# A change to a kernel

A Trainium2 kernel in Tile. Each change is traced through the code before it is run; then its result is given, and at the end why.

## The inputs

From the reference program:

~~~python
D_MODEL = 1024
BATCH = 1
SEQ = 512
DEPTH = 4
GRID_W = 64
CTX_LEN = 256
N_MIXERS = 3
HEAD_DIM = 64
WA_HEADS = D_MODEL // HEAD_DIM
WA_KV_HEADS = WA_HEADS // 4
WA_GROUP = WA_HEADS // WA_KV_HEADS
WINDOW = 128
BLOCK = 128
DA_HEADS = D_MODEL // (2 * HEAD_DIM)
D_FF = 128 * ((8 * D_MODEL // 3 + 127) // 128)
CONV_W = 3
ROPE_BASE = 10000.0
EPS = 1e-6
F32 = jnp.float32
kernel_name = "hybrid_interleaved_dit_trunk"
_drawn_inputs = setup_inputs
def setup_inputs(seed: int = 0) -> dict:
    key = jax.random.key(seed)
    ks = iter(jax.random.split(key, 256))
    def nrm(shape, scale):
        return jax.random.normal(next(ks), shape, F32) * scale
    def gain(n):
        return 1.0 + nrm((n,), 0.02)
    D = D_MODEL
    p = {}
    p["x"] = nrm((BATCH, SEQ, D), 1.0)
    p["c"] = nrm((BATCH, D), 1.0)
    p["ctx"] = nrm((BATCH, CTX_LEN, D), 1.0)
    p["c_ctx"] = nrm((D,), 1.0)
    for i in range(DEPTH):
        kind = i % N_MIXERS
        pre = "l%d_" % i
        p[pre + "ada_w"] = nrm((D, 6 * D), 0.5 * D ** -0.5)
        p[pre + "ada_b"] = nrm((6 * D,), 0.02)
        p[pre + "norm1"] = gain(D)
        p[pre + "norm2"] = gain(D)
        if kind == 0:
            p[pre + "sc_in"] = nrm((D, 3 * D), D ** -0.5)
            p[pre + "sc_conv"] = nrm((CONV_W, D), CONV_W ** -0.5)
            p[pre + "sc_out"] = nrm((D, D), D ** -0.5)
        elif kind == 1:
            p[pre + "wa_qkv"] = nrm((D, (WA_HEADS + 2 * WA_KV_HEADS) * HEAD_DIM), D ** -0.5)
            p[pre + "wa_qnorm"] = gain(HEAD_DIM)
            p[pre + "wa_knorm"] = gain(HEAD_DIM)
            p[pre + "wa_sink"] = nrm((WA_HEADS,), 0.5)
            p[pre + "wa_out"] = nrm((WA_HEADS * HEAD_DIM, D), (WA_HEADS * HEAD_DIM) ** -0.5)
        else:
            p[pre + "da_qkv"] = nrm((D, 3 * D), D ** -0.5)
            p[pre + "da_qnorm"] = gain(HEAD_DIM)
            p[pre + "da_knorm"] = gain(HEAD_DIM)
            p[pre + "da_lq1"] = nrm((HEAD_DIM,), 0.1)
            p[pre + "da_lk1"] = nrm((HEAD_DIM,), 0.1)
            p[pre + "da_lq2"] = nrm((HEAD_DIM,), 0.1)
            p[pre + "da_lk2"] = nrm((HEAD_DIM,), 0.1)
            p[pre + "da_subln"] = gain(2 * HEAD_DIM)
            p[pre + "da_out"] = nrm((D, D), D ** -0.5)
        p[pre + "ffn_up"] = nrm((D, 2 * D_FF), D ** -0.5)
        p[pre + "ffn_conv_w"] = nrm((CONV_W, D_FF), CONV_W ** -0.5)
        p[pre + "ffn_conv_b"] = nrm((D_FF,), 0.02)
        p[pre + "ffn_down"] = nrm((D_FF, D), D_FF ** -0.5)
    return p
def setup_inputs(seed=0):
    import zlib
    import numpy as np
    out = dict(_drawn_inputs(seed))
    spreads = {}
    factors = {'l0_norm1': 3.896,
     'l0_norm2': 8.0,
     'l0_ffn_conv_b': 8.0,
     'l1_ada_b': 2.936,
     'l1_norm1': 8.0,
     'l1_norm2': 8.0,
     'l1_wa_qnorm': 8.0,
     'l1_wa_knorm': 8.0,
     'l1_wa_sink': 8.0,
     'l1_ffn_conv_b': 24.05,
     'l2_norm1': 30.78,
     'l2_norm2': 22.522,
     'l2_da_qnorm': 39.249,
     'l2_da_knorm': 45.543,
     'l2_da_lq1': 16.773,
     'l2_da_lk1': 3.392,
     'l2_da_lq2': 64.0,
     'l2_da_lk2': 5.394,
     'l2_da_subln': 64.0,
     'l2_ffn_conv_b': 32.589,
     'l3_norm1': 5.43,
     'l3_norm2': 64.0,
     'l3_ffn_conv_b': 64.0}
    for name, (base, spread) in spreads.items():
        noise = np.random.default_rng([zlib.crc32(name.encode()), seed]).standard_normal(out[name].shape)
        drawn = base * np.exp(spread * noise) if base else spread * noise
        out[name] = jnp.asarray(drawn.astype(out[name].dtype))
    for name, factor in factors.items():
        out[name] = (out[name] * factor).astype(out[name].dtype)
    return out
~~~

## The kernel

This version passes the check below. Parts that the changes do not touch are left out, as marked.

~~~python
import math
from contextlib import ExitStack
import concourse.bass as bass
import concourse.tile as tile
from concourse import mybir
from concourse.masks import make_identity
F32 = mybir.dt.float32
F32R = mybir.dt.float32r
AF = mybir.ActivationFunctionType
ALU = mybir.AluOpType
AX = mybir.AxisListType
PSUM = bass.MemoryType.PSUM
P = 128
D = 1024
KC = D // P
SEQ = 512
CTX = 256
TOK = SEQ + CTX
D_FF = 2816
NF = D_FF // P
DEPTH = 4
HD = 64
EPS = 1e-6
LAM_INIT = 0.8 - 0.6 * math.exp(-0.3 * 2)
LAT = (0, SEQ, 0)
H0, H1 = (0, SEQ // 2, 0), (0, SEQ // 2, SEQ // 2)
CTXS = (1, CTX, 0)
REGIONS = (CTXS, LAT)
OFF = {0: 0, 1: SEQ}
def parts_of(regions):
    return [q for r in regions for q in ((H0, H1) if r is LAT else (r,))]
GRP = 2
class Trunk:
    def __init__(self, tc, A, out, stop=None):
        self.tc, self.nc, self.A, self.out, self.stop = tc, tc.nc, A, out, stop
        self.xside = "left"
    def plan_weights(self):
        A = self.A
# ... lines 39 to 76 left out
    def _fetch(self):
        i = len(self.wraw)
        raw = self.wpool.tile([P, D], F32, name=f"wr{i}", tag="wr", bufs=self.WR)
        self.nc.sync.dma_start(raw, self.wplan[i])
        self.wraw.append(raw)
    def _split(self):
        i = len(self.wready)
        raw = self.wraw[i]
        hi = self.wpool.tile([P, D], F32R, name=f"wh{i}", tag="wh", bufs=self.WS)
        lo = self.wpool.tile([P, D], F32R, name=f"wl{i}", tag="wl", bufs=self.WS)
        self.nc.scalar.copy(hi, raw)
        self.nc.vector.tensor_tensor(lo, raw, hi.bitcast(F32), ALU.subtract)
        self.wready.append((hi, lo))
        self.wraw[i] = None
    def get_w(self, src):
        i = self.wpos
        while len(self.wraw) < min(len(self.wplan), i + self.LR):
            self._fetch()
        while len(self.wready) < min(len(self.wplan), i + self.LA + 1):
            self._split()
        assert self.wplan[i] is src or repr(self.wplan[i]) == repr(src)
        self.wpos += 1
        r = self.wready[i]
        self.wready[i] = None
        return r
    def ps(self, name):
        return self.pp.tile([P, 1024], F32, name=name, tag="ps", bufs=2)
    def pb(self, name):
        return self.pp.tile([P, 512], F32, name=name, tag="pb", bufs=4)
    def pt(self, name):
        return self.pp.tile([P, 512], F32, name=name, tag="pb", bufs=4)
    def small(self, n, name):
        return self.cp.tile([P, n], F32, name=name, tag=f"sm{n}", bufs=8)
    def ntmp(self, name, dt=F32):
        return self.cp.tile([P, SEQ], dt, name=name, tag="nt", bufs=4)
    def mm3(self, ps, wh, wl, xh, xl, first, last):
        mm = self.nc.tensor.matmul
        mm(ps, wh, xh, start=first, stop=False)
        mm(ps, wh, xl, start=False, stop=False)
        mm(ps, wl, xh, start=False, stop=last)
    def tr(self, out, x):
        self.nc.tensor.transpose(out.bitcast(F32R), x, self.identr)
    def rstd(self, v, src, n, width):
        nc = self.nc
        nc.vector.tensor_scalar(v, src, 1.0 / width, EPS, ALU.mult, ALU.add)
        r = self.small(n, "rstd")
        nc.gpsimd.tensor_tensor(r, v, self.mhalf[:, :n], ALU.pow)
        return r
    def bcast_cols(self, ps, r, n):
        for t in range(n):
            self.nc.tensor.matmul(ps[:, t * P:(t + 1) * P], r[:, t:t + 1].to_broadcast([P, P]), self.ident,
                                  start=True, stop=True)
    def setup(self, es):
        tc, nc, A = self.tc, self.nc, self.A
        self.cp = cp = es.enter_context(tc.tile_pool(name="const", bufs=1))
        self.pp = es.enter_context(tc.tile_pool(name="psum", bufs=1, space=PSUM))
        self.WR, self.WS = 3, 5
        self.wpool = es.enter_context(tc.tile_pool(name="w", bufs=1))
        pk = cp.tile([P, self.A["pack"].shape[1]], F32, name="pack")
        nc.sync.dma_start(pk, self.A["pack"])
        pos = 0
        def take(*dims):
            nonlocal pos
            n = math.prod(dims)
            v = pk[:, pos:pos + n]
            pos += n
            if len(dims) == 2:
                return v.rearrange("p (a b) -> p a b", b=dims[1])
            return v
        craw = take(KC, 2)
        self.cpair = cp.tile([P, KC, 2], F32, name="csilu")
        nc.scalar.activation(self.cpair, craw, AF.Silu)
        self.ident = cp.tile([P, P], F32, name="ident")
        make_identity(nc, self.ident)
        self.identr = cp.tile([P, P], F32R, name="identr")
        nc.vector.tensor_copy(self.identr, self.ident)
        self.ones = cp.tile([P, P], F32, name="ones")
        nc.gpsimd.memset(self.ones, 1.0)
        self.mhalf = cp.tile([P, 8], F32, name="mhalf")
# ... lines 156 to 165 left out
        for l in range(DEPTH):
            for s in ((0, 1) if l < 3 else (0,)):
                self.mods[l, s] = cp.tile([P, 6, KC], F32, name=f"mod{l}_{s}")
        hL = [cp.tile([P, SEQ], F32, name=f"hL{k}") for k in range(KC)]
        self.hC2 = [cp.tile([P, 2, CTX], F32, name=f"hC{k}") for k in range(KC // 2)]
        hC = [self.hC2[k // 2][:, k % 2, :] for k in range(KC)]
        self.h = {0: hL, 1: hC}
    def load_h(self):
        for k in range(KC):
            self.nc.sync.dma_start(self.h[1][k], self.A["ctx"][k])
        for k in range(KC):
            self.nc.sync.dma_start(self.h[0][k], self.A["x"][k])
    def ada_vecs(self, l, m):
        return (0, 1) if l < 2 or (l == 2 and m < 2) else (0,)
    def ada_first(self, m):
        nc = self.nc
        acc = self.ps(f"adaf{m}")
        for k in range(KC):
            raw = self.wpool.tile([P, D], F32, name=f"adaf{m}_{k}", tag="wr", bufs=self.WR)
            nc.sync.dma_start(raw, self.A["l0_ada_w"][k, m])
            for j in (0, 512):
                nc.tensor.matmul(acc[0:2, j:j + 512], self.cpair[:, k, :], raw[:, j:j + 512], start=k == 0, stop=k == KC - 1)
        yield
        row = self.adap.tile([2, D], F32, name=f"adar{m}", tag="acc0", bufs=2)
        nc.vector.tensor_copy(row, acc[0:2, :])
        pst = self.pb(f"adat{m}")[:, :2 * KC]
        for j in range(KC):
            nc.tensor.transpose(pst[:, 2 * j:2 * j + 2], row[:, j * P:(j + 1) * P], self.ident[0:2, 0:2])
        pv = pst.rearrange("p (k v) -> p v k", v=2)
        for v in (0, 1):
            nc.vector.tensor_tensor(self.mods[0, v][:, m, :], pv[:, v, :], self.ada_b[0][:, m, :], ALU.add)
        yield
    def ada_mod(self, l, m):
        nc = self.nc
        vecs = self.ada_vecs(l, m)
        acc = {v: self.adap.tile([P, D], F32, name=f"acc{l}_{m}_{v}", tag=f"acc{v}", bufs=2 - v) for v in vecs}
        for k in range(KC):
            raw = self.wpool.tile([P, D], F32, name=f"adaw{l}_{m}_{k}", tag="wr", bufs=self.WR)
            nc.sync.dma_start(raw, self.A[f"l{l}_ada_w"][k, m])
            for v in vecs:
                c = self.cpair[:, k, v:v + 1]
                if k == 0:
                    nc.scalar.activation(acc[v], raw, AF.Copy, scale=c)
                else:
                    nc.vector.scalar_tensor_tensor(acc[v], raw, c, acc[v], ALU.mult, ALU.add)
            yield
        for v in vecs:
            nc.gpsimd.partition_all_reduce(acc[v], acc[v], P, bass.bass_isa.ReduceOp.add)
            i = (l * 6 + m) * 2 + v
            nc.gpsimd.dma_start(self.arow[i:i + 1, :], acc[v][0:1, :])
            col = self.small(KC, "acol")
            nc.gpsimd.dma_start(col, self.arow[i].rearrange("(k p) -> p k", p=P))
            nc.vector.tensor_tensor(self.mods[l, v][:, m, :], col, self.ada_b[l][:, m, :], ALU.add)
        yield
    def ada_run(self, which):
        for l, m in which:
            yield from self.ada_mod(l, m)
    def tick(self, n):
        for _ in range(n):
            if next(self.ada, "end") == "end":
                break
    def norm_steps(self, l, s, second):
# ... lines 228 to 231 left out
        mod = self.mods[l, sid]
        g = (self.g2 if second else self.g1)[l]
        base = 3 if second else 0
        gsc = self.small(KC, "gsc")
        nc.vector.scalar_tensor_tensor(gsc, mod[:, base + 1, :], 1.0, g, ALU.add, ALU.mult)
        acc = self.ntmp("nacc")[:, :T]
        for k in range(KC):
            if k == 0:
                nc.scalar.activation(acc, h[0], AF.Square)
            else:
                sq = self.ntmp("nsq")[:, :T]
                nc.scalar.activation(sq, h[k], AF.Square)
                nc.gpsimd.tensor_tensor(acc, acc, sq, ALU.add)
            yield
        yield
        yield
        nt = T // P
        pst = self.pt("nps")
        for t in range(nt):
            nc.tensor.matmul(pst[:, t * P:(t + 1) * P], acc[:, t * P:(t + 1) * P], self.ones, start=True, stop=True)
        v = self.small(nt, "nv")
        r = self.rstd(v, pst.rearrange("p (t q) -> p t q", q=P)[:, :nt, 0], nt, D)
        yield
        yield
        rb = pst[:, T:2 * T]
        self.bcast_cols(rb, r, nt)
        yield
        xs = []
        self.xn_next[s] = xs
        for k in range(KC):
            t1 = self.cp.tile([P, T], F32, name="nt1", tag="n1", bufs=3)
            nc.vector.scalar_tensor_tensor(t1, h[k], gsc[:, k:k + 1], rb, ALU.mult, ALU.mult)
            hi = xp.tile([P, T], F32R, name=f"xh{sid}_{off}_{k}", tag=f"xh{sid}", bufs=KC * (2 - sid))
            lo = xp.tile([P, T], F32R, name=f"xl{sid}_{off}_{k}", tag=f"xl{sid}", bufs=KC * (2 - sid))
            sh = mod[:, base, k:k + 1]
            nc.scalar.activation(hi, t1, AF.Identity, bias=sh)
            nc.vector.scalar_tensor_tensor(lo, t1, sh, hi.bitcast(F32), ALU.add, ALU.subtract)
            xs.append((hi, lo))
            if k % 2:
                yield
    def project(self, src, xn, regions, name):
        wh, wl = self.get_w(src)
        ps = self.ps(name)
        for s in parts_of(regions):
            sid, T, off = s
            o = ps[:, OFF[sid] + off:OFF[sid] + off + T]
            for k in range(KC):
                xh, xl = xn[s][k]
                w = slice(k * P, (k + 1) * P)
                self.mm3(o, wh[:, w], wl[:, w], xh, xl, k == 0, k == KC - 1)
        return ps
    def down_steps(self, units, ws, gate, parts, pools):
        nc = self.nc
        n = 0
        for part in parts:
            for oc in range(KC):
                for sid, T, off in part:
                    ps = pools[n % len(pools)]("pd")[:, :T]
                    n += 1
                    for i, u in enumerate(units):
                        xh, xl = [v[:, off:off + T] for v in u[sid]]
                        w = slice(oc * P, (oc + 1) * P)
                        self.mm3(ps, ws[i][0][:, w], ws[i][1][:, w], xh, xl, i == 0, i == len(units) - 1)
                    hk = self.h[sid][oc][:, off:off + T]
                    nc.vector.scalar_tensor_tensor(hk, ps, gate[sid][:, oc:oc + 1], hk, ALU.mult, ALU.add)
                    yield
    def down(self, units, rows, gate, streams, split=False):
        ws = [self.get_w(r) for r in rows]
        if split:
            self.boundary(units, ws, gate, parts_of(streams))
            return
        for _ in self.down_steps(units, ws, gate, [list(streams)], (self.pt, self.pb)):
            pass
    def begin(self, s):
        if self.next is None or s not in parts_of(self.next[1]):
            return iter(())
        if self.xn_next is None:
            self.close_x()
            self.open_x()
            self.xn_next = {}
        return self.norm_steps(self.next[0], s, self.next[2])
    def boundary(self, units, ws, gate, parts, before=()):
        prev = list(before)
        for s in parts:
            nrm = self.begin(s)
            for _ in self.down_steps(units, ws, gate, [[s]], (self.pt, self.pb)):
                next(nrm, None)
                for g in prev:
                    next(g, None)
            for g in prev:
                for _ in g:
                    pass
            prev = [nrm]
        for _ in prev[0]:
            pass
    def fill(self, n):
        while n and self.filler:
            if next(self.filler[0], self) is self:
                self.filler.pop(0)
            else:
                n -= 1
    def pads(self, y, streams):
        self.gp = []
        for i in range(2):
            g = y.tile([P, TOK + 4], F32, name=f"gp{i}")
            for col in (0, SEQ + 1, TOK + 2):
                self.nc.gpsimd.memset(g[:, col:col + 1], 0.0)
            self.gp.append(g)
    def taps(self, y, gp, w, b, n):
        nc = self.nc
        t = y.tile([P, TOK + 2], F32, name="cv", tag="cv", bufs=3)[:, :n]
        if b is None:
            nc.vector.tensor_scalar(t, gp[:, 1:1 + n], w[:, 1:2], 1.0, ALU.mult, ALU.mult)
        else:
            nc.vector.tensor_scalar(t, gp[:, 1:1 + n], w[:, 1:2], b, ALU.mult, ALU.add)
        nc.vector.scalar_tensor_tensor(t, gp[:, 0:n], w[:, 0:1], t, ALU.mult, ALU.add)
        nc.vector.scalar_tensor_tensor(t, gp[:, 2:2 + n], w[:, 2:3], t, ALU.mult, ALU.add)
        return t
    def unit(self, y, t, ps, streams):
        nc = self.nc
        W = sum(T for _, T, _ in streams)
        m = y.tile([P, TOK], F32, name="fm", tag="fm", bufs=2)
        for sid, T, _ in streams:
# ... lines 355 to 357 left out
        hi = y.tile([P, TOK], F32R, name="mh", tag="mh", bufs=2 * GRP)
        lo = y.tile([P, TOK], F32R, name="ml", tag="ml", bufs=2 * GRP)
        nc.scalar.copy(hi[:, :W], m[:, :W])
        nc.vector.tensor_tensor(lo[:, :W], m[:, :W], hi[:, :W].bitcast(F32), ALU.subtract)
        return {sid: (hi[:, OFF[sid]:OFF[sid] + T], lo[:, OFF[sid]:OFF[sid] + T]) for sid, T, _ in streams}
    def span(self, streams):
        return TOK + 1 if len(streams) == 2 else SEQ
    def pairs(self, n, up, rows, gate, streams, ticks):
        prev = None
        for g in range(n // GRP + 1):
            cur = None
            if g < n // GRP:
                fs = list(range(g * GRP, g * GRP + GRP))
                us = []
                for f in fs:
                    us.append(up(f))
                    if f < n - GRP:
                        self.tick(ticks)
                cur = (us, [rows[f] for f in fs])
            if prev is not None:
                self.down(*prev, gate, streams, split=(g == n // GRP))
            prev = cur
    def ffn(self, l, xn, streams, y, ticks=0):
        nc, A = self.nc, self.A
        n = self.span(streams)
        def up(f):
            gp = self.gp[f % 2]
            pg = self.project(A[f"l{l}_ffn_up"][NF + f], xn, streams, "pg")
            for sid, T, _ in streams:
                o = OFF[sid]
                nc.scalar.copy(gp[:, o + sid + 1:o + sid + 1 + T], pg[:, o:o + T])
            t = self.taps(y, gp, self.fcw[l][:, f, :], self.fcb[l][:, f:f + 1], n)
            nc.scalar.activation(t, t, AF.Silu)
            pa = self.project(A[f"l{l}_ffn_up"][f], xn, streams, "pa")
            return self.unit(y, t, pa, streams)
        gate = {sid: self.mods[l, sid][:, 5, :] for sid, _, _ in streams}
        self.pairs(NF, up, A[f"l{l}_ffn_down"], gate, streams, ticks)
    def conv_mixer(self, l, xn, streams, y, ticks=0):
        nc, A = self.nc, self.A
        n = self.span(streams)
        W = sum(T for _, T, _ in streams)
        win = A[f"l{l}_sc_in"]
        def up(c):
            gp = self.gp[c % 2]
            pc = self.project(win[KC + c], xn, streams, "pc")
            cs = y.tile([P, TOK], F32, name="cs", tag="fm", bufs=2)
            nc.scalar.copy(cs[:, :W], pc[:, :W])
            ph = self.project(win[2 * KC + c], xn, streams, "ph")
            for sid, T, _ in streams:
                o = OFF[sid]
                nc.vector.tensor_tensor(gp[:, o + sid + 1:o + sid + 1 + T], cs[:, o:o + T], ph[:, o:o + T], ALU.mult)
            t = self.taps(y, gp, self.scw[l][:, c, :], None, n)
            pb = self.project(win[c], xn, streams, "pb")
            return self.unit(y, t, pb, streams)
        gate = {sid: self.mods[l, sid][:, 2, :] for sid, _, _ in streams}
        self.pairs(KC, up, A[f"l{l}_sc_out"], gate, streams, ticks)
    def rope_tables(self, l, kind, yt):
        nc, A = self.nc, self.A
        cosf = yt.tile([P, SEQ // P, HD], F32, name=f"cos{l}", tag="pt", bufs=self.PT)
        nc.sync.dma_start(cosf, A["cos"])
        sinf = yt.tile([P, SEQ // P, HD], F32, name=f"sin{l}", tag="pt", bufs=self.PT)
        nc.sync.dma_start(sinf, A["sin"])
        gains = yt.tile([P, 2, 2, HD], F32, name=f"gain{l}")
        nc.sync.dma_start(gains, A[f"l{l}_gain"])
        tabs = {}
        for which, sc in (("q", HD ** -0.5), ("k", 1.0)):
# ... lines 424 to 426 left out
            gc = yt.tile([P, SEQ // P, HD], F32, name=f"gc{l}{which}")
            gs = yt.tile([P, SEQ // P, HD], F32, name=f"gs{l}{which}")
# ... lines 429 to 433 left out
    def qk_post(self, ps, n, tab, tt, out, y):
        nc = self.nc
        gain, gc, gs = tab
        sq = y.tile([P, 512], F32, name="pq", tag="pt", bufs=self.PT)[:, :n * HD]
# ... lines 438 to 441 left out
        t0 = y.tile([P, 512], F32, name="pt0", tag="pt", bufs=self.PT)[:, :n * HD]
# ... lines 443 to 445 left out
        o3 = out.rearrange("p (h d) -> p h d", d=HD)
        if tt is None:
            nc.vector.tensor_tensor(o3, t0.rearrange("p (h d) -> p h d", d=HD), gain[:, None, :].to_broadcast(sh3), ALU.mult)
            return
        u = y.tile([P, 512], F32, name="pu", tag="pt", bufs=self.PT)[:, :n * HD]
        nc.vector.tensor_tensor(u.rearrange("p (h d) -> p h d", d=HD), t0.rearrange("p (h d) -> p h d", d=HD),
                                gc[:, tt, None, :].to_broadcast(sh3), ALU.mult)
        w = y.tile([P, 512], F32, name="pw", tag="pt", bufs=self.PT)[:, :n * HD]
# ... lines 454 to 460 left out
    def tok_x(self, xn, tt):
        s, o = ((H0, H1, CTXS)[tt // 2], tt % 2 * P)
        return [(xh[:, o:o + P], xl[:, o:o + P]) for xh, xl in xn[s]]
    def tok_project(self, srcs, xn, tts, post):
        ws = [self.get_w(s) for s in srcs]
        for i, tt in enumerate(tts):
# ... lines 467 to 477 left out
    def window_gqa(self, xn):
        nc, A = self.nc, self.A
        yc = self.tc.tile_pool(name="y1", bufs=1, side=self.yside)
        y = yc.__enter__()
        NT = TOK // P
        self.PT = 3
        ytc = self.tc.tile_pool(name="yt1", bufs=1, side=self.yside)
# ... lines 485 to 487 left out
        nsink = y.tile([P, 16], F32, name="nsink")
        nc.vector.tensor_scalar(nsink, sink, -1.0, None, ALU.mult)
        identr = self.identr
        kT1 = {0: y.tile([P, 4, SEQ], F32R, name="kT1L"), 1: y.tile([P, 4, CTX], F32R, name="kT1C")}
        kT2 = {0: y.tile([P, 2, SEQ], F32R, name="kT2L"), 1: y.tile([P, 2, CTX], F32R, name="kT2C")}
        vh = [y.tile([P, 256], F32R, name=f"vh{t}") for t in range(NT)]
        vl = [y.tile([P, 256], F32R, name=f"vl{t}") for t in range(NT)]
        qraw = [y.tile([P, D], F32, name=f"qraw{t}") for t in range(NT)]
        def rope_tt(tt):
            return tt if tt < SEQ // P else None
        def post_kv(tt, ps):
            nc.scalar.copy(vh[tt], ps[:, 256:512])
            nc.vector.tensor_tensor(vl[tt], ps[:, 256:512], vh[tt].bitcast(F32), ALU.subtract)
            kr = yt.tile([P, 512], F32, name="kr", tag="pt", bufs=self.PT)[:, :256]
            self.qk_post(ps[:, 0:256], 4, tabs["k"], rope_tt(tt), kr, yt)
            ks = yt.tile([P, 4, 2, HD], F32R, name="ks", tag="pt", bufs=self.PT)
            kl = yt.tile([P, 512], F32R, name="kl", tag="pt", bufs=self.PT)[:, :256]
# ... lines 505 to 518 left out
            def post_q(tt, ps, grp=grp):
                self.qk_post(ps, 8, tabs["q"], rope_tt(tt), qraw[tt][:, grp * 512:(grp + 1) * 512], yt)
# ... lines 521 to 523 left out
        mc = self.tc.tile_pool(name="mid", bufs=1, side=self.xside)
        mp = mc.__enter__()
        xb = self.open_x()
        maskf = xb.tile([P, 384], F32, name="maskf", tag="P", bufs=8)
# ... lines 528 to 532 left out
        mask = xb.tile([P, 384], F32R, name="mask")
        nc.vector.tensor_copy(mask, maskf)
        def pre(j, tt):
            half = j % 2
            qs = xb.tile([P, 4, 2, HD], F32R, name="qs", tag="qs", bufs=1)
            q3 = qraw[tt][:, j * 256:(j + 1) * 256].rearrange("p (h d) -> p h d", d=HD)
            nc.scalar.copy(qs[:, :, half, :], q3)
            nc.vector.tensor_tensor(qs[:, :, 1 - half, :], q3, qs[:, :, half, :].bitcast(F32), ALU.subtract)
            pt = self.pb("pqt")
            for i in range(4):
                self.tr(pt[:, i * P:(i + 1) * P], qs[:, i].rearrange("p a d -> p (a d)"))
            qT = xb.tile([P, 4, P], F32R, name="qT", tag="qT", bufs=2)
            nc.scalar.copy(qT, pt.rearrange("p (i t) -> p i t", i=4))
            return qT
        def keys_of(tt):
            if tt >= SEQ // P:
                return [4, 5], 0, 0
            b0, b1 = max(0, tt - 1), min(SEQ // P - 1, tt + 1)
            return list(range(b0, b1 + 1)) + [4, 5], b0, (b1 - b0 + 1) * P
        def scores(j, tt, qT, plist):
            hs = slice((j % 2) * HD, (j % 2) * HD + HD)
            keys, b0, nl = keys_of(tt)
            nk = nl + CTX
            lo0 = 512 - nl
            nm = self.small(4, "nm")
            sums = self.small(4, "sums")
            for i in range(4):
                s = self.ps("psS")
                if nl:
                    o = s[:, lo0:512]
                    m0 = (b0 - (tt - 1)) * P
                    nc.tensor.matmul(o, identr, mask[:, m0:m0 + nl], start=True, stop=False)
                    nc.tensor.matmul(o, qT[:, i, :], kT1[0][:, j, b0 * P:b0 * P + nl], start=False, stop=False)
                    nc.tensor.matmul(o, qT[hs, i, :], kT2[0][hs, j // 2, b0 * P:b0 * P + nl], start=False, stop=True)
                o = s[:, 512:768]
                nc.tensor.matmul(o, qT[:, i, :], kT1[1][:, j, :], start=True, stop=False)
                nc.tensor.matmul(o, qT[hs, i, :], kT2[1][hs, j // 2, :], start=False, stop=True)
                sv = s[:, lo0:lo0 + nk]
                hd = 4 * j + i
                nc.vector.tensor_reduce(nm[:, i:i + 1], sv, axis=AX.X, op=ALU.max, negate=True)
                nc.vector.tensor_tensor(nm[:, i:i + 1], nm[:, i:i + 1], nsink[:, hd:hd + 1], ALU.min)
                p = xb.tile([P, 640], F32, name="pP", tag="P", bufs=8)[:, :nk]
                nc.scalar.activation(p, sv, AF.Exp, bias=nm[:, i:i + 1], accum_out=sums[:, i:i + 1])
                plist.append(p)
                yield
            es = self.small(4, "es")
            nc.vector.tensor_tensor(es, nm, sink[:, 4 * j:4 * j + 4], ALU.add)
            nc.scalar.activation(es, es, AF.Exp)
            nc.vector.tensor_tensor(sums, sums, es, ALU.add)
            rs = self.small(4, "rs")
            nc.vector.reciprocal(rs, sums)
            for i in range(4):
                nc.gpsimd.tensor_scalar(plist[i], plist[i], rs[:, i:i + 1], 1.0, ALU.mult, ALU.mult)
        def values(j, tt, plist, mid):
            half = j % 2
            hs = slice(half * HD, half * HD + HD)
            keys, b0, nl = keys_of(tt)
            po = self.pb("pO")
            vs = slice((j // 2) * P, (j // 2) * P + P)
            for n, kt in enumerate(keys):
                pT = self.pt("pPT")
                for i in range(4):
                    nc.tensor.transpose(pT[:, i * P:(i + 1) * P], plist[i][:, n * P:(n + 1) * P], self.ident)
                th, tl = self.ntmp("pTh", F32R), self.ntmp("pTl", F32R)
                nc.scalar.copy(th, pT)
                nc.vector.tensor_tensor(tl, pT, th.bitcast(F32), ALU.subtract)
                self.mm3(po, vh[kt][:, vs], vl[kt][:, vs], th, tl, n == 0, n == len(keys) - 1)
                yield
            mh, ml = mid
            o = tt * P if nl else tt * P - SEQ
            pv = po[hs].rearrange("p (c t) -> p c t", c=4)
            nc.scalar.copy(mh[hs, :, o:o + P], pv)
            nc.vector.tensor_tensor(ml[hs, :, o:o + P], pv, mh[hs, :, o:o + P].bitcast(F32), ALU.subtract)
        gate = {sid: self.mods[1, sid][:, 2, :] for sid, _, _ in REGIONS}
        units = []
        for pr in range(2):
            for s, ts in ((CTXS, (4, 5)), (LAT, (0, 1, 2, 3))):
                units += [(pr, s, tt, 2 * pr + e, tt == ts[0] and e == 0, tt == ts[-1] and e == 1) for tt in ts for e in (0, 1)]
        mids, ws, qTs, pls = {}, {}, {}, {}
        for u in range(2):
            qTs[u] = pre(units[u][3], units[u][2])
        def start(u):
            pls[u] = []
            return scores(units[u][3], units[u][2], qTs.pop(u), pls[u])
        for _ in start(0):
            pass
        for u, (pr, s, tt, j, first, last) in enumerate(units):
            if first:
                mids[pr, s] = [mp.tile([P, 4, s[1]], F32R, name=f"m{x}{s[0]}", tag=f"m{x}{s[0]}", bufs=1 + s[0]) for x in "hl"]
            run = [values(j, tt, pls.pop(u), mids[pr, s])]
            if u + 1 < len(units):
                run.insert(0, start(u + 1))
            n = 0
            while run:
                run = [g for g in run if next(g, self) is not self]
                n += 1
                if n == 2 and u + 2 < len(units):
                    qTs[u + 2] = pre(units[u + 2][3], units[u + 2][2])
                self.fill(1)
            if last:
                if s is CTXS:
                    ws[pr] = [self.get_w(A["l1_wa_out"][pr * 4 + c]) for c in range(4)]
                mh, ml = mids[pr, s]
                us = [{s[0]: (mh[:, c, :], ml[:, c, :])} for c in range(4)]
                if u + 1 < len(units):
                    self.filler.append(self.down_steps(us, ws[pr], gate, [[s]], (self.pb,)))
        self.fill(1000)
        self.close_x()
        yc.__exit__(None, None, None)
        self.xside = self.yside
        nrm = self.begin(CTXS)
        for _ in range(KC):
            next(nrm, None)
        self.boundary(us, ws[1], gate, (H0, H1), [nrm])
        mc.__exit__(None, None, None)
    def diff_attn(self, xn):
        nc, A = self.nc, self.A
        yc = self.tc.tile_pool(name="y2", bufs=1, side=self.yside)
        y = yc.__enter__()
        NT = TOK // P
        self.PT = 4
        ytc = self.tc.tile_pool(name="yt2", bufs=1, side=self.yside)
        dr = self.tc.tile_pool(name="vsp", bufs=1, space=bass.MemoryType.DRAM)
        vsp = dr.__enter__().tile([8, P, NT, P], F32, name="vspill")
        nlam = y.tile([P, 1], F32, name="nlam")
        kraw = [y.tile([P, D], F32, name=f"kraw{t}") for t in range(NT)]
        qraw = {}
        for t in range(4):
            qraw[0, t] = self.hC2[t].rearrange("p a t -> p (a t)")
            qraw[1, t] = y.tile([P, 512], F32, name=f"qraw1_{t}")
        yt = ytc.__enter__()
        tabs = self.rope_tables(2, "da", yt)
        lq = yt.tile([P, 4, HD], F32, name="lq", tag="pt", bufs=self.PT)
        nc.sync.dma_start(lq, A["l2_lam"])
        lp = yt.tile([P, 2, HD], F32, name="lp", tag="pt", bufs=self.PT)
# ... lines 668 to 670 left out
        nc.scalar.activation(ls, ls, AF.Exp)
        nc.vector.scalar_tensor_tensor(nlam, ls[:, 1:2], LAM_INIT, ls[:, 0:1], ALU.subtract, ALU.subtract)
        subg = self.subln
        nc.vector.tensor_scalar(subg, subg, 1.0 - LAM_INIT, None, ALU.mult)
        tts = list(range(NT))
        for grp in range(2):
            def post_v(tt, ps, grp=grp):
                vt = yt.tile([P, 4, P], F32, name="vt", tag="pt", bufs=self.PT)
                nc.scalar.copy(vt, ps.rearrange("p (h e) -> p h e", h=4))
                nc.sync.dma_start(vsp[grp * 4:grp * 4 + 4, :, tt, :].rearrange("h p e -> p h e"), vt)
            self.tok_project([A["l2_da_qkv"][4 + grp, kp] for kp in range(4)], xn, tts, post_v)
        for grp in range(2):
            def post_k(tt, ps, grp=grp):
                self.qk_post(ps, 8, tabs["k"], tt if tt < 4 else None, kraw[tt][:, grp * 512:(grp + 1) * 512], yt)
            self.tok_project([A["l2_da_qkv"][2 + grp, kp] for kp in range(4)], xn, tts, post_k)
        for grp in range(2):
            def post_q(tt, ps, grp=grp):
                self.qk_post(ps, 8, tabs["q"], tt, qraw[grp, tt], yt)
            self.tok_project([A["l2_da_qkv"][grp, kp] for kp in range(4)], xn, tts[:4], post_q)
        ytc.__exit__(None, None, None)
        self.close_x()
        mc = self.tc.tile_pool(name="mid", bufs=1, side=self.xside)
        mp = mc.__enter__()
        xb = self.open_x()
        def prep(hd, st):
            cs = slice(hd * P, (hd + 1) * P)
            vr = xb.tile([P, NT, P], F32, name="vr", tag="vr", bufs=1)
            nc.sync.dma_start(vr, vsp[hd])
            vh = xb.tile([P, NT, P], F32R, name="vh", tag="vhl", bufs=4)
            vl = xb.tile([P, NT, P], F32R, name="vl", tag="vhl", bufs=4)
            nc.scalar.copy(vh, vr)
            nc.gpsimd.tensor_tensor(vl, vr, vh.bitcast(F32), ALU.subtract)
            kT1 = [xb.tile([P, TOK], F32R, name=f"kT1_{c}", tag="kT1", bufs=4) for c in range(2)]
            kT2 = xb.tile([P, TOK], F32R, name="kT2", tag="kT2", bufs=2)
            st.update(vh=vh, vl=vl, kT1=kT1, kT2=kT2)
            yield
            for t0 in (0, 2, 4):
                ks = xb.tile([P, 2, 2, 2, HD], F32R, name="ks", tag="ks", bufs=2)
                kl = xb.tile([P, 2, P], F32R, name="kl", tag="kl", bufs=2)
                for a in range(2):
                    k3 = kraw[t0 + a][:, cs].rearrange("p (c d) -> p c d", c=2)
                    nc.scalar.copy(ks[:, a], k3[:, :, None, :].to_broadcast([P, 2, 2, HD]))
                    nc.vector.tensor_tensor(kl[:, a].rearrange("p (c d) -> p c d", c=2), k3, ks[:, a, :, 0, :].bitcast(F32), ALU.subtract)
                yield
                pt = self.pb("pkt")
                for a in range(2):
                    for c in range(2):
                        self.tr(pt[:, c * 256 + a * P:c * 256 + (a + 1) * P],
                                            ks[:, a, c].rearrange("p e d -> p (e d)"))
                for c in range(2):
                    nc.scalar.copy(kT1[c][:, t0 * P:(t0 + 2) * P], pt[:, c * 256:(c + 1) * 256])
                yield
                pt = self.pb("pkt2")
                for a in range(2):
                    self.tr(pt[:, a * P:(a + 1) * P], kl[:, a])
                nc.scalar.copy(kT2[:, t0 * P:(t0 + 2) * P], pt[:, :256])
                yield
        def qprep(hd, tt):
            st = xb.tile([P, 4, HD], F32R, name="qst", tag="qst", bufs=2)
            qc = (hd % 4) * P
            q3 = qraw[hd // 4, tt][:, qc:qc + P].rearrange("p (c d) -> p c d", c=2)
            nc.scalar.copy(st[:, 0:4:3, :], q3)
            nc.vector.tensor_tensor(st[:, 1:3, :], q3, st[:, 0:4:3, :].bitcast(F32), ALU.subtract)
            pt = self.pb("pqt")
            for c in range(2):
                self.tr(pt[:, c * P:(c + 1) * P], st[:, 2 * c:2 * c + 2].rearrange("p a d -> p (a d)"))
            qT = xb.tile([P, 2, P], F32R, name="qT", tag="qT", bufs=3)
            nc.scalar.copy(qT, pt[:, :256].rearrange("p (c t) -> p c t", c=2))
            return qT
        def scores(hd, qp, st, avs):
            kT1, kT2, s0 = st["kT1"], st["kT2"], st["s0"]
            for tt in (2 * qp, 2 * qp + 1):
                qT = qprep(hd, tt)
                yield
                s1 = self.small(1, "s1")
                sums = [s0[:, tt:tt + 1], s1]
                pts = []
                for c in range(2):
                    s = self.ps("psS")
                    hs = slice(c * HD, c * HD + HD)
                    for a, b in ((0, 512), (512, 768)):
                        nc.tensor.matmul(s[:, a:b], qT[:, c, :], kT1[c][:, a:b], start=True, stop=False)
                        nc.tensor.matmul(s[:, a:b], qT[hs, c, :], kT2[hs, a:b], start=False, stop=True)
                    nm = self.small(1, "nm")
                    nc.vector.tensor_reduce(nm, s[:, :TOK], axis=AX.X, op=ALU.max, negate=True)
                    p = xb.tile([P, TOK], F32, name="pP", tag="P", bufs=6)
                    nc.scalar.activation(p, s[:, :TOK], AF.Exp, bias=nm, accum_out=sums[c])
                    pts.append(p)
                    yield
                rs = self.small(1, "rs")
                nc.vector.reciprocal(rs, s1)
                nc.vector.scalar_tensor_tensor(rs, rs, nlam, s0[:, tt:tt + 1], ALU.mult, ALU.mult)
                nc.vector.scalar_tensor_tensor(pts[0], pts[1], rs, pts[0], ALU.mult, ALU.add)
                avs.append(pts[0])
        def values(qp, st, avs):
            vh, vl, oraw = st["vh"], st["vl"], st["oraw"]
            po = self.pb("pO")[:, :256]
            for n in range(0, NT, 2):
                pT = self.pt("pPT")
                for b in range(2):
                    for i in range(2):
                        nc.tensor.transpose(pT[:, b * 256 + i * P:b * 256 + (i + 1) * P],
                                            avs[i][:, (n + b) * P:(n + b + 1) * P], self.ident)
                th = xb.tile([P, 2, 256], F32R, name="aTh", tag="aT", bufs=4)
                tl = xb.tile([P, 2, 256], F32R, name="aTl", tag="aT", bufs=4)
                pv = pT.rearrange("p (b t) -> p b t", b=2)
                nc.scalar.copy(th, pv)
                nc.vector.tensor_tensor(tl, pv, th.bitcast(F32), ALU.subtract)
                for b in range(2):
                    t = n + b
                    self.mm3(po, vh[:, t, :], vl[:, t, :], th[:, b, :], tl[:, b, :], t == 0, t == NT - 1)
                yield
            nc.scalar.copy(oraw[:, qp * 256:(qp + 1) * 256], po)
        def finish(st, us):
            oraw, s0 = st["oraw"], st["s0"]
            sq = self.ntmp("osq")
            nc.scalar.activation(sq, oraw, AF.Square)
            yield
            pss = self.pb("oss")
            for t in range(4):
                nc.tensor.matmul(pss[:, t * P:(t + 1) * P], sq[:, t * P:(t + 1) * P], self.ones, start=True, stop=True)
            e = self.small(4, "oe")
            nc.vector.scalar_tensor_tensor(e, s0, EPS, s0, ALU.mult, ALU.mult)
            v = self.small(4, "ov")
            nc.vector.scalar_tensor_tensor(v, pss.rearrange("p (t q) -> p t q", q=P)[:, :, 0], 1.0 / P, e, ALU.mult, ALU.add)
            r = self.small(4, "rstd")
            nc.gpsimd.tensor_tensor(r, v, self.mhalf[:, :4], ALU.pow)
            yield
            yield
            pst = self.pb("ops")
            self.bcast_cols(pst, r, 4)
            on = self.ntmp("on")
            nc.vector.scalar_tensor_tensor(on, oraw, subg, pst, ALU.mult, ALU.mult)
            mh = mp.tile([P, SEQ], F32R, name="mh", tag="mh", bufs=3)
            ml = mp.tile([P, SEQ], F32R, name="ml", tag="ml", bufs=3)
            nc.scalar.copy(mh, on)
            nc.vector.tensor_tensor(ml, on, mh.bitcast(F32), ALU.subtract)
            us.append({0: (mh, ml)})
            yield
        gate = {0: self.mods[2, 0][:, 2, :]}
        states = [dict() for _ in range(8)]
        for _ in prep(0, states[0]):
            pass
        avs = {}
        def out_proj(us, hd):
            ws = [self.get_w(A["l2_da_out"][hd - 1 + i]) for i in range(2)]
            if hd < 7:
                yield from self.down_steps(us, ws, gate, [[LAT]], (self.pb,))
            else:
                self.last = (us, ws)
        def start(v):
            hd, qp = divmod(v, 2)
            st = states[hd]
            if qp == 0:
                st["s0"] = self.small(4, "s0")
                st["oraw"] = self.ntmp("oraw")
            avs[v] = []
            return scores(hd, qp, st, avs[v])
        us = []
        prepper = None
        for _ in start(0):
            pass
        for v in range(16):
            hd, qp = divmod(v, 2)
            run = [values(qp, states[hd], avs.pop(v))]
            if qp == 0 and hd < 7:
                prepper = prep(hd + 1, states[hd + 1])
            if qp == 1 and prepper is not None:
                for _ in prepper:
                    pass
                prepper = None
            if v + 1 < 16:
                run.insert(0, start(v + 1))
            while run:
                run = [g for g in run if next(g, self) is not self]
                if prepper is not None:
                    next(prepper, None)
                    next(prepper, None)
                self.fill(2)
            if qp == 1:
                self.filler.append(finish(states[hd], us))
                if hd % 2:
                    self.filler.append(out_proj(us, hd))
                    us = []
        self.fill(1000)
        dr.__exit__(None, None, None)
        self.close_x()
        yc.__exit__(None, None, None)
        self.xside = self.yside
        self.boundary(*self.last, gate, (H0, H1))
        mc.__exit__(None, None, None)
    def run(self):
# ... lines 863 to 865 left out
        dp = es.enter_context(tc.tile_pool(name="arow", bufs=1, space=bass.MemoryType.DRAM))
        self.arow = dp.tile([12 * DEPTH, D], F32, name="adarows")
        self.plan_weights()
        adac = tc.tile_pool(name="ada", bufs=1, side=self.yside)
        self.adap = adac.__enter__()
        f1, f0 = self.ada_first(1), self.ada_first(0)
        next(f1)
        self.load_h()
        next(f0)
        next(f1)
        next(f0)
        self.ada = self.ada_run([(0, m) for m in (2, 4, 3)])
        phases = [(0, REGIONS, False), (0, REGIONS, True), (1, REGIONS, False), (1, REGIONS, True),
# ... lines 879 to 881 left out
        self.xn_next = None
        self.next = phases[0]
        for s in parts_of(REGIONS):
            for _ in self.begin(s):
                pass
        for i, (l, streams, second) in enumerate(phases):
            xn, self.xn_next = self.xn_next, None
            self.next = phases[i + 1] if i + 1 < len(phases) else None
            if l % 3 == 0 and not second:
                yc = tc.tile_pool(name=f"y{i}", bufs=1, side=self.yside)
                y = yc.__enter__()
                self.pads(y, streams)
                self.conv_mixer(l, xn, streams, y, ticks=5)
            elif not second:
                (self.window_gqa if l == 1 else self.diff_attn)(xn)
            else:
                if l % 3:
                    yc = tc.tile_pool(name=f"y{i}", bufs=1, side=self.yside)
# ... lines 900 to 903 left out
                if l in (1, 2):
                    adac = tc.tile_pool(name=f"ada{l}", bufs=1, side=self.yside)
                    self.adap = adac.__enter__()
                    self.ada = self.ada_run([(l + 1, m) for m in (1, 0, 2, 4, 3, 5)])
                self.ffn(l, xn, streams, y, ticks=4 if l == 0 else 3)
                self.tick(1000)
                if l == 0:
# ... lines 911 to 914 left out
                if l == 0:
                    adac.__exit__(None, None, None)
            if self.done(f"{'ffn' if second else 'mix'}{l}"):
                if l % 3 == 0 and not second:
                    yc.__exit__(None, None, None)
                    if l == 0:
# ... lines 921 to 929 left out
    def open_x(self):
        self.xc = self.tc.tile_pool(name="x", bufs=1, side=self.xside)
        self.xp = self.xc.__enter__()
        return self.xp
    def close_x(self):
        if self.xc is not None:
            self.xc.__exit__(None, None, None)
            self.xc = None
    @property
    def yside(self):
        return "right" if self.xside == "left" else "left"
    def done(self, name):
        return self.stop == name
def _layout(i):
# ... lines 944 to 946 left out
    C = np.ascontiguousarray
    def chan(v):
        return C(v.reshape(-1, P).T)
    a["x"] = C(f["x"][0].T.reshape(KC, P, SEQ))
    a["ctx"] = C(f["ctx"][0].T.reshape(KC, P, CTX))
    for l in range(DEPTH):
        p = f"l{l}_"
        a[p + "ada_w"] = C(f[p + "ada_w"].reshape(KC, P, 6, D).transpose(0, 2, 1, 3))
        def cols(w):
            return C(w.reshape(KC, P, -1, P).transpose(2, 1, 0, 3).reshape(-1, P, D))
        def rows(w):
            return C(w.reshape(-1, P, D))
        def groups(w):
            return C(w.reshape(KC // 2, 2, P, -1, 512).transpose(3, 0, 2, 1, 4).reshape(-1, KC // 2, P, D))
        a[p + "ffn_up"] = cols(f[p + "ffn_up"])
        a[p + "ffn_down"] = rows(f[p + "ffn_down"])
        if l % 3 == 0:
            a[p + "sc_in"] = cols(f[p + "sc_in"])
            a[p + "sc_out"] = rows(f[p + "sc_out"])
            continue
        kind = "wa" if l == 1 else "da"
        a[f"{p}{kind}_qkv"] = groups(f[f"{p}{kind}_qkv"])
        wo = f[f"{p}{kind}_out"]
# ... lines 970 to 972 left out
    def taps(w):
        return w.reshape(3, -1, P).transpose(2, 1, 0)
    def rep(v):
        return np.broadcast_to(v, (P,) + v.shape)
    def gain(g):
        return rep(np.stack([g, g.reshape(2, 2, HD // 4)[:, ::-1].reshape(HD)]))
    L = range(DEPTH)
# ... lines 980 to 999 left out
def kernel(**inputs):
# ... lines 1001 to 1005 left out
    A = {k: nc.dram_tensor(k, v.shape, mybir.dt.from_np(v.dtype), kind="ExternalInput").ap() for k, v in arrays.items()}
    out = nc.dram_tensor("out", (KC, P, SEQ), F32, kind="ExternalOutput").ap()
# ... lines 1008 to 1013 left out
~~~

## The check

Each version is built for the chip and then run in the instruction-level simulator with its race detector on. The run must end, and the outputs must be finite and agree with the reference within bounds. A version can fail by a data race, a semaphore race, a deadlock, NaN or inf, wrong values, a read of memory that it has not written, or a refusal by the build. The simulator fills memory that was never written with NaN and refuses most reads of bytes that still belong to an earlier tile. Tile gives a tile its slot at its first write; tiles of one tag take their slots in the order in which the code first writes them, while other ready work may be reordered; a deadlock over slots is found when the kernel is built.

## Change 1, to the kernel above

~~~diff
--- before.py
+++ after.py
@@ -324,6 +324,13 @@
             prev = [nrm]
         for _ in prev[0]:
             pass
+    def weave(self, run, slots, every):
+        for i in range(slots):
+            for g, n in run:
+                for _ in range((i + 1) * n // slots - i * n // slots):
+                    next(g, None)
+            if (i + 1) % every == 0:
+                self.fill(1)
     def fill(self, n):
         while n and self.filler:
             if next(self.filler[0], self) is self:
@@ -696,14 +703,9 @@
             cs = slice(hd * P, (hd + 1) * P)
             vr = xb.tile([P, NT, P], F32, name="vr", tag="vr", bufs=1)
             nc.sync.dma_start(vr, vsp[hd])
-            vh = xb.tile([P, NT, P], F32R, name="vh", tag="vhl", bufs=4)
-            vl = xb.tile([P, NT, P], F32R, name="vl", tag="vhl", bufs=4)
-            nc.scalar.copy(vh, vr)
-            nc.gpsimd.tensor_tensor(vl, vr, vh.bitcast(F32), ALU.subtract)
             kT1 = [xb.tile([P, TOK], F32R, name=f"kT1_{c}", tag="kT1", bufs=4) for c in range(2)]
             kT2 = xb.tile([P, TOK], F32R, name="kT2", tag="kT2", bufs=2)
-            st.update(vh=vh, vl=vl, kT1=kT1, kT2=kT2)
-            yield
+            st.update(kT1=kT1, kT2=kT2)
             for t0 in (0, 2, 4):
                 ks = xb.tile([P, 2, 2, 2, HD], F32R, name="ks", tag="ks", bufs=2)
                 kl = xb.tile([P, 2, P], F32R, name="kl", tag="kl", bufs=2)
@@ -725,6 +727,12 @@
                     self.tr(pt[:, a * P:(a + 1) * P], kl[:, a])
                 nc.scalar.copy(kT2[:, t0 * P:(t0 + 2) * P], pt[:, :256])
                 yield
+            vh = xb.tile([P, NT, P], F32R, name="vh", tag="vhl", bufs=4)
+            vl = xb.tile([P, NT, P], F32R, name="vl", tag="vhl", bufs=4)
+            nc.scalar.copy(vh, vr)
+            nc.gpsimd.tensor_tensor(vl, vr, vh.bitcast(F32), ALU.subtract)
+            st.update(vh=vh, vl=vl)
+            yield
         def qprep(hd, tt):
             st = xb.tile([P, 4, HD], F32R, name="qst", tag="qst", bufs=2)
             qc = (hd % 4) * P
@@ -739,9 +747,11 @@
             return qT
         def scores(hd, qp, st, avs):
             kT1, kT2, s0 = st["kT1"], st["kT2"], st["s0"]
-            for tt in (2 * qp, 2 * qp + 1):
-                qT = qprep(hd, tt)
-                yield
+            qTs = {0: qprep(hd, 2 * qp)}
+            yield
+            for n in range(2):
+                tt = 2 * qp + n
+                qT = qTs.pop(n)
                 s1 = self.small(1, "s1")
                 sums = [s0[:, tt:tt + 1], s1]
                 pts = []
@@ -757,6 +767,9 @@
                     nc.scalar.activation(p, s[:, :TOK], AF.Exp, bias=nm, accum_out=sums[c])
                     pts.append(p)
                     yield
+                    if n == 0 and c == 0:
+                        qTs[1] = qprep(hd, tt + 1)
+                        yield
                 rs = self.small(1, "rs")
                 nc.vector.reciprocal(rs, s1)
                 nc.vector.scalar_tensor_tensor(rs, rs, nlam, s0[:, tt:tt + 1], ALU.mult, ALU.mult)
@@ -765,21 +778,27 @@
         def values(qp, st, avs):
             vh, vl, oraw = st["vh"], st["vl"], st["oraw"]
             po = self.pb("pO")[:, :256]
-            for n in range(0, NT, 2):
-                pT = self.pt("pPT")
-                for b in range(2):
-                    for i in range(2):
-                        nc.tensor.transpose(pT[:, b * 256 + i * P:b * 256 + (i + 1) * P],
-                                            avs[i][:, (n + b) * P:(n + b + 1) * P], self.ident)
-                th = xb.tile([P, 2, 256], F32R, name="aTh", tag="aT", bufs=4)
-                tl = xb.tile([P, 2, 256], F32R, name="aTl", tag="aT", bufs=4)
-                pv = pT.rearrange("p (b t) -> p b t", b=2)
-                nc.scalar.copy(th, pv)
-                nc.vector.tensor_tensor(tl, pv, th.bitcast(F32), ALU.subtract)
-                for b in range(2):
-                    t = n + b
-                    self.mm3(po, vh[:, t, :], vl[:, t, :], th[:, b, :], tl[:, b, :], t == 0, t == NT - 1)
-                yield
+            ts = []
+            for n in range(0, NT + 2, 2):
+                if n < NT:
+                    pT = self.pt("pPT")
+                    for b in range(2):
+                        for i in range(2):
+                            nc.tensor.transpose(pT[:, b * 256 + i * P:b * 256 + (i + 1) * P],
+                                                avs[i][:, (n + b) * P:(n + b + 1) * P], self.ident)
+                    th = xb.tile([P, 2, 256], F32R, name="aTh", tag="aT", bufs=4)
+                    tl = xb.tile([P, 2, 256], F32R, name="aTl", tag="aT", bufs=4)
+                    pv = pT.rearrange("p (b t) -> p b t", b=2)
+                    nc.scalar.copy(th, pv)
+                    nc.vector.tensor_tensor(tl, pv, th.bitcast(F32), ALU.subtract)
+                    ts.append((th, tl))
+                    yield
+                if n:
+                    th, tl = ts.pop(0)
+                    for b in range(2):
+                        t = n - 2 + b
+                        self.mm3(po, vh[:, t, :], vl[:, t, :], th[:, b, :], tl[:, b, :], t == 0, t == NT - 1)
+                    yield
             nc.scalar.copy(oraw[:, qp * 256:(qp + 1) * 256], po)
         def finish(st, us):
             oraw, s0 = st["oraw"], st["s0"]
@@ -832,21 +851,18 @@
             pass
         for v in range(16):
             hd, qp = divmod(v, 2)
-            run = [values(qp, states[hd], avs.pop(v))]
-            if qp == 0 and hd < 7:
-                prepper = prep(hd + 1, states[hd + 1])
-            if qp == 1 and prepper is not None:
+            run = [(values(qp, states[hd], avs.pop(v)), 7)]
+            if (v == 0 or qp == 1) and hd + 1 + qp < 8:
+                prepper = prep(hd + 1 + qp, states[hd + 1 + qp])
+            if v + 1 < 16:
+                run.insert(0, (start(v + 1), 7))
+            if prepper is not None:
+                run.append((prepper, 5 if v else 10))
+            self.weave(run, 12, 2)
+            if qp == 0 and prepper is not None:
                 for _ in prepper:
                     pass
                 prepper = None
-            if v + 1 < 16:
-                run.insert(0, start(v + 1))
-            while run:
-                run = [g for g in run if next(g, self) is not self]
-                if prepper is not None:
-                    next(prepper, None)
-                    next(prepper, None)
-                self.fill(2)
             if qp == 1:
                 self.filler.append(finish(states[hd], us))
                 if hd % 2:
~~~

### Trace

**Step 1: the hunks in order.**
- `weave` is new. It spreads each generator's `n` nexts over `slots` slots and calls `self.fill(1)` every `every` slots.
- `prep`: `vh`, `vl` (tag `vhl`, 4 slots) move from before to after the key loop, and `st.update` is split. `vr` (1 slot) is held longer. Tags `kT1` (4) and `kT2` (2) keep their code.
- `scores`: the second `qprep` moves between the two score maps of the first `tt`. It touches tags `qst` (2), `qT` (3) and `pb`.
- `values`: transposes run one pair ahead of the matmuls. It touches tags `pb` (4 banks), `aT` (4) and `P` (6, read).
- Driver: `prep` runs up to two heads ahead, spread over two values of `v`; `weave(run, 12, 2)` replaces the `while` loop.

**Step 2: does each generator get enough nexts?** `scores` yields after the first `qprep`, after n=0 c=0, after the second `qprep`, after n=0 c=1, and after n=1 c=0 and c=1. That is 6 yields, and the 7th next does the last `avs.append`. `values` yields at n=0 once, at n=2 and n=4 twice each, and at n=6 once. That is also 6, and the 7th next issues `nc.scalar.copy(oraw...)`. The sum of `(i + 1) * 7 // 12 - i * 7 // 12` over i=0..11 is 7, landing at i=1,3,5,6,8,10,11. Both generators are exhausted, so `avs[v+1]` holds two tiles when `avs.pop` is reached.

**Step 3: prep counts.** Three trips give 9 yields and the `vh` part gives one, so 10. At v=0 the driver passes 10. At v=1 (hd 0, qp 1) it creates `prep(2)` and gives 5; v=2 gives 5 more and drains it. At v=11 `prep(7)` begins, and v=12 drains it. At v=13, hd + 1 + qp = 8, so none is made and `prepper` is None. For even v above 0 the condition is false and the old prepper is kept.

**Step 4: is the state present when read?** `scores` for head 1 begins in v=1 and reads `st["kT1"]`; `prep(1)` was drained in v=0. Head 2's scores begin in v=3, after the drain in v=2. `values` reads `st["vh"]` at its first next: head 1 at v=2 and head 2 at v=4, both later than the second `st.update`. Head 7 is ready at v=12 and its scores begin at v=13. Generator bodies run late, so no key is missing.

**Step 5: could running two heads ahead overwrite live keys?** At v=1 `prep(2)` writes `kT1` at its second next, and the slots are full with heads 0 and 1. The last reader of head 0's keys is `scores` of unit 1, issued in v=0. At v=1 the scores are unit 2's, head 1. Middle trip: v=7 starts `prep(5)` while scores of unit 8 read head 4; head 3's keys were last read in v=6. `kT2` with two slots follows the same schedule. The wanted slot's last reader always precedes the new write in code order.

**Step 6: vh/vl and vr.** `prep(2)` reaches its tenth next in v=2, and head 0's `vh` was last read by unit 1's values in v=1. Head 1 holds the other two slots. If the tiles had stayed at the top of `prep`, their first write would have fallen in v=1, beside those reads; the move places it after. `vr` has one slot: the next head's DMA is issued only after the earlier prep has been drained, so its readers are already in the code. The subtraction on GpSimd uses SBUF operands only.

**Step 7: aT.** The values steps are: 1 T0, 2 T2, 3 mm0, 4 T4, 5 mm2, 6 mm4, 7 copy. T0 and T2 take four `aT` tiles. T4 needs T0's pair, released by mm0 at step 3, before step 4. The next unit's T0 comes after mm2. `ts.pop(0)` is FIFO, and `t = n - 2 + b` runs 0..5, matching the V chunks; `t == 0` starts and `t == NT - 1` stops.

**Step 8: P.** Live at a unit's start are two tiles in `avs[v]`, and the scores of v+1 write four more: at most 6. Even under a strict rotation, the third new tile is written at scores step 5, while the last transpose of `avs[v]` is values step 4. No Scalar activation waits on a copy queued behind it.

**Step 9: PSUM.** `ps` uses 2×2 banks and `pb` 4, all 8. `pO` is first written at step 3 and held to step 7. Does anything else hold a `pb` bank over a yield? `qprep`, both `pkt` tiles, `pPT`, `oss`, `ops` and `down_steps`' `pd` (its printed lines) are each written and read before their yield. At most one bank is retained, and three circulate. `pO` has its own bank, so a `start=True` elsewhere cannot clear its written-bits; per the Trainium skill's PSUM page the clearing covers the one bank that the output lies in.

**Step 10: qT and small tiles.** `qTs[0]` is still read at c=1 while `qTs[1]` exists: two of three `qT` slots. The index `tt + 1` at n=0 equals 2·qp+1, the right query tile. `qst` is consumed inside `qprep`. `nm`, `s1` and `rs` stay short-lived within 8 slots.

**Step 11: is filler starved?** Each v gives 6 fills. `finish` has 4 yields and `out_proj` 8. Two heads need 16 against 24 available. `finish(0)` ends in v=2; `finish(1)` and `out_proj` fill v=4 and v=5 exactly. Head 2's `finish` starts in v=6, so `mh` (3 slots) sees at most two held. `oraw` of head h is first written at i=11 of v=2h, after `finish(h-1)` used its `nt` tiles by i=7. The `get_w` order stays FIFO, and `fill(1000)` still empties the queue, setting `self.last`.

**Step 12: partly hidden code.** The omitted lines of `qk_post`, `tok_project` and the others are not changed by this diff, and nothing is assumed of them.

**Step 13: weighing.** No fault was found. The riskiest new access is the write of `kT1`/`kT2` two heads ahead. It is closed by `(v == 0 or qp == 1) and hd + 1 + qp < 8`, which starts it only after the old head's last scores were issued. The arithmetic is the same as before, only reordered, so the forecast is that the version passes.

Verdict before the run: it passes the check (chance of passing: 94 in 100).

### Result

The version passed the check.

## Why change 1 passed

A near version read memory that it had not written, or went out of bounds:

~~~text
RuntimeError: Attempt to read data for sbuf tensor kT1_0_21101 (id: 2368) accessed memory that's potentially conflicting with
  - acc2_0_1_14526 (line 201, 
~~~

From that version to this one:

~~~diff
--- before.py
+++ after.py
@@ -704,12 +704,7 @@
             vr = xb.tile([P, NT, P], F32, name="vr", tag="vr", bufs=1)
             nc.sync.dma_start(vr, vsp[hd])
-            vh = xb.tile([P, NT, P], F32R, name="vh", tag="vhl", bufs=4)
-            vl = xb.tile([P, NT, P], F32R, name="vl", tag="vhl", bufs=4)
-            nc.scalar.copy(vh, vr)
-            nc.gpsimd.tensor_tensor(vl, vr, vh.bitcast(F32), ALU.subtract)
             kT1 = [xb.tile([P, TOK], F32R, name=f"kT1_{c}", tag="kT1", bufs=4) for c in range(2)]
             kT2 = xb.tile([P, TOK], F32R, name="kT2", tag="kT2", bufs=2)
-            st.update(vh=vh, vl=vl, kT1=kT1, kT2=kT2)
-            yield
+            st.update(kT1=kT1, kT2=kT2)
             for t0 in (0, 2, 4):
                 ks = xb.tile([P, 2, 2, 2, HD], F32R, name="ks", tag="ks", bufs=2)
@@ -733,4 +728,10 @@
                 nc.scalar.copy(kT2[:, t0 * P:(t0 + 2) * P], pt[:, :256])
                 yield
+            vh = xb.tile([P, NT, P], F32R, name="vh", tag="vhl", bufs=4)
+            vl = xb.tile([P, NT, P], F32R, name="vl", tag="vhl", bufs=4)
+            nc.scalar.copy(vh, vr)
+            nc.gpsimd.tensor_tensor(vl, vr, vh.bitcast(F32), ALU.subtract)
+            st.update(vh=vh, vl=vl)
+            yield
         def qprep(hd, tt):
             st = xb.tile([P, 4, HD], F32R, name="qst", tag="qst", bufs=2)
@@ -852,12 +853,12 @@
             hd, qp = divmod(v, 2)
             run = [(values(qp, states[hd], avs.pop(v)), 7)]
-            if qp == 0 and hd < 7:
-                prepper = prep(hd + 1, states[hd + 1])
+            if (v == 0 or qp == 1) and hd + 1 + qp < 8:
+                prepper = prep(hd + 1 + qp, states[hd + 1 + qp])
             if v + 1 < 16:
                 run.insert(0, (start(v + 1), 7))
             if prepper is not None:
-                run.append((prepper, 6))
+                run.append((prepper, 5 if v else 10))
             self.weave(run, 12, 2)
-            if qp == 1 and prepper is not None:
+            if qp == 0 and prepper is not None:
                 for _ in prepper:
                     pass
~~~

The likeliest break is head hd+1's scores running before its keys are complete. `scores` reads `kT1[c][:, a:b]` up to column 768 at its second next. What protects this is that head hd+1 is complete in v = 2hd, one v before its first scores; the drain under `if qp == 0 and prepper is not None:` then finds nothing left to issue. `5 if v else 10` and the start one odd v earlier supply all ten nexts by then.

The near version started prep(1) at v=0 with 6 nexts and drained it only after the weave of v=1. There next 1 went to `vh`/`vl`, next 6 wrote columns 256:512 of `kT1`, and next 9 was to write 512:768, at i=5 of v=1. Head 1's scores reach the matmul on `(512, 768)` at i=3. That reads bytes still holding `acc2_0_1`, which is what the message reports for `kT1_0`. That this is head 1's tile and this column range is likely; the message names neither.

Starting two heads ahead stays sound because head hd's last scores are issued in v = 2hd, before prep(hd+2) writes in v = 2hd+1. With `vh`/`vl` last, they are first written in v = 2hd+2, after head hd's last value matmuls in v = 2hd+1. The deciding rule, no read before the write, comes from the task's check and the message.

The trace in hindsight. The forecast was right. Steps 3 and 4 decided it: ten nexts at v=0 and five plus five afterwards, all before the next head's scores. That is exactly the ordering the near version lacked. Step 13 ranked the overwrite of old keys as riskiest, while the near run shows the early read of new keys, which step 4 had closed. Recounted: 7 nexts for `scores` and `values`, 10 for `prep`, 6 fills per v, 16 of 24 fills used per two heads. The pass settles the slot reuse in steps 5 to 8 and the bank use in step 9 for the simulator only; a run on a chip is not run. Step 12 left the omitted lines alone.

To carry over. When a producer generator is metered by counts across software-pipelined iterations, compare the next that writes each slice with the slot where its consumer first reads it, and check that the drain stands before the iteration that starts the consumer.
